# A change to a kernel

A Trainium2 kernel in raw Bass. Each change is traced through the code before it is run; then its result is given, and at the end why.

## The inputs

From the reference program:

~~~python
D_MODEL = 1024
BATCH = 1
SEQ = 512
DEPTH = 2
CHUNK = 64
Q_BLOCK = 128
EPS = 1e-6
NEG_INF = -1e30
MLA_HEADS = 8
QK_NOPE = 64
QK_ROPE = 32
V_HEAD = 64
Q_LORA = 256
KV_LORA = 128
ROPE_THETA = 10000.0
MLA_WIDTH = MLA_HEADS * V_HEAD
POOL_WINDOWS = (2, 4, 8, 16)
POOL_GROUPS = 4
POOL_GROUP_DIM = 64
POOL_WIDTH = POOL_GROUPS * POOL_GROUP_DIM
POOL_MAX_WIN = 16
SGU_BLOCK = 128
SGU_GROUPS = 4
SGU_GROUP_DIM = 64
SGU_WIDTH = SGU_GROUPS * SGU_GROUP_DIM
CONV_K = 3
CONV_WIDTH = 256
N_BRANCH = 4
D_FF = ((8 * D_MODEL + 3 * 256 - 1) // (3 * 256)) * 256
IN_SIZES = (Q_LORA, KV_LORA, QK_ROPE, POOL_WIDTH, SGU_WIDTH, SGU_WIDTH,
            CONV_WIDTH, CONV_WIDTH, CONV_WIDTH, N_BRANCH * D_MODEL)
IN_WIDTH = sum(IN_SIZES)
N_A = DEPTH // 2
N_B = DEPTH - N_A
LEFT_CHUNKS = 8
BAND = (LEFT_CHUNKS + 1) * CHUNK
PAD = LEFT_CHUNKS * CHUNK
D_RNN = D_MODEL
LRU_BLOCKS = 8
LRU_BW = D_RNN // LRU_BLOCKS
CONV_W = 4
LRU_C = 8.0
N_HEADS = 16
HEAD_DIM = D_MODEL // N_HEADS
def setup_inputs(seed=0):
    out = dict(first_inputs(seed))
    for name, value in second_inputs(seed + 1).items():
        if name != "x":
            out[name + "_2"] = value
    return out
def setup_inputs(seed=0):
    import zlib
    import numpy as np
    out = dict(_drawn_inputs(seed))
    spreads = {}
    factors = {'g_cq': 6.738,
     'g_ckv': 4.102,
     'a_norm_2': 4.298,
     'a_conv_b_2': 3.94,
     'a_b_gate_2': 8.0,
     'kv_norm_2': 8.0,
     'k_norm_2': 8.0,
     'b_norm_2': 8.0,
     'b_q_norm_2': 8.0,
     'b_rel_bias_2': 8.0}
    for name, (base, spread) in spreads.items():
        noise = np.random.default_rng([zlib.crc32(name.encode()), seed]).standard_normal(out[name].shape)
        drawn = base * np.exp(spread * noise) if base else spread * noise
        out[name] = __import__('jax').numpy.asarray(drawn.astype(out[name].dtype))
    for name, factor in factors.items():
        out[name] = (out[name] * factor).astype(out[name].dtype)
    return out
~~~

## The kernel

This version passes the check below. Parts that the changes do not touch are left out, as marked.

~~~python
import concourse.bass as bass
from concourse import mybir
from contextlib import ExitStack
F32 = mybir.dt.float32
F32R = mybir.dt.float32r
ALU = mybir.AluOpType
ACT = mybir.ActivationFunctionType
AX = mybir.AxisListType
P = 128
S = 512
D = 1024
DT = D // P
# ... lines 13 to 21 left out
FFN_WINDOWS, FFN_PLAIN = 16, 2
FFN_PAIRS = FFN_WINDOWS - FFN_PLAIN
COPY_G, COPY_R1, COPY_V, COPY_R2 = range(4)
BANK_Q, BANK_G, BANK_V, BANK_R = 4, 5, 6, 7
WSLOTS = 4
# ... lines 27 to 81 left out
def build(nc, xT, w_all, vecs, cossin, win_fix, pool_w, sgu_wT, sgu_b, sgu_g, bias2, outT):
# ... lines 83 to 179 left out
    with ctx:
        ps = ctx.enter_context(nc.psum_tensor("ps", [P, 8, S], F32))
# ... lines 182 to 184 left out
        w_hi_ready, w_lo_ready, w_used, unit_out = sem("w_hi_ready"), sem("w_lo_ready"), sem("w_used"), sem("unit_out")
# ... lines 186 to 220 left out
        g_copy, g_c, g_dmm, g_dout = sem("g_copy"), sem("g_c"), sem("g_dmm"), sem("g_dout")
# ... lines 222 to 287 left out
        def window_unit(l, w, j=0):
            return first_units(l)["ffn"] + 8 + 3 * w + j
        def ffn_pair(l, w):
            return FFN_PAIRS * l + w - FFN_PLAIN
# ... lines 292 to 337 left out
        def _(eng):
# ... lines 339 to 362 left out
            def lows(a, b):
                first, last = -(-a // WSLOTS), b // WSLOTS
                for u in range(a, first * WSLOTS):
                    low(u, u % WSLOTS)
                with eng.Fori(first, last) as i:
                    for s in range(WSLOTS):
                        low(i * WSLOTS + s, s)
                for u in range(last * WSLOTS, b):
# ... lines 371 to 384 left out
            def low_gated(l, w):
                u, q = window_unit(l, w), ffn_pair(l, w)
# ... lines 387 to 433 left out
            for name, u0 in DOUBLE:
                lows(at, u0 + 4)
                pooled(name)
                at = u0 + 4
                if name.startswith("pre_ffn"):
                    l = int(name[-1])
                    lows(at, window_unit(l, FFN_PLAIN))
                    for w in range(FFN_PLAIN, FFN_WINDOWS):
                        low_gated(l, w)
                    at = window_unit(l, FFN_WINDOWS)
# ... lines 444 to 466 left out
        def _(act):
# ... lines 468 to 511 left out
            def tick_and_split(u0, tile):
                for k in range(DT):
                    tick(u0 + k)
# ... lines 515 to 598 left out
            for l in range(L1):
# ... lines 600 to 640 left out
                    i.then_inc(hi_ready, 1)
                for u in range(w0 + 12, w0 + 14):
                    tick(u)
                for k in range(2):
                    act.wait_ge(src_ready, SRC[f"sgu{l}"] + k + 1)
                    nc.scalar.activation(Y_hi[:, 6 + k, :], XS[:, k, :], ACT.Copy).then_inc(hi_ready, 1)
                for u in range(w0 + 14, w0 + U_IN):
                    tick(u)
                for h in range(H1):
                    slot(l, h)
                gate(l, H1 - 1, 0)
                for m, u in enumerate((U["ya"], U["ya"] + 1, U["ya"] + 2, None, U["ya"] + 3, None, None, None)):
                    if u is not None:
                        tick(u)
                    merge_hi(l, m)
                tick(U["out"])
                def post_square(name, u0, k):
                    norm_tile(name, lambda k: Dn[:, k, :], (unit_out, u0), k, None, None)
                def post_root(name, u0, src, ready):
                    nc.scalar.activation(hn[:, 0, 0:1], ones[:, 0:1], ACT.Sqrt)
                    if name.startswith("post_mix"):
                        tick(u0)
                    norm_tile(name, src, ready, DT - 1, None, None)
                    norm_root(name, D, by_token=True)
                    if name.startswith("post_ffn"):
                        tick(u0)
                    tick(u0 + 1)
                for k in range(1, U_OUT):
                    tick(U["out"] + k)
                    post_square(f"post_mix{l}", U["out"], k - 1)
                post_root(f"post_mix{l}", U["ffn"], lambda k: ps[:, (U["out"] + k) % 4, :], (w_used, U["out"]))
                norm(f"pre_ffn{l}", lambda k: X[:, k, :], (x_done, XDONE[f"post_mix{l}"]), D, True, H_dst)
                tick(U["ffn"] + 2)
                tick(U["ffn"] + 3)
                def swish(t, j):
                    e = t + l * FT
                    act.wait_ge(f_lin, e + 1)
                    nc.scalar.activation(fb[:, j % 2, :], fa[:, j % 2, :], ACT.Silu).then_inc(f_act, 1)
                def product_hi(t, j, y):
                    act.wait_ge(src_ready, SRC[f"ffn{l}"] + t + 1)
                    nc.scalar.activation(Y_hi[:, y, :], XS[:, j % 2, :], ACT.Copy).then_inc(hi_ready, 1)
                def tokens_split(k):
                    nc.scalar.activation(T_raw[:, 0:3:2, k, :], X[:, k, :].rearrange("p (h c) -> p h c", c=HS), ACT.Copy,
                                         scale=v(f"pre_ffn{l}", k)).then_inc(t_raw, 1)
                def hi_tokens(t):
                    act.wait_ge(t_sum, l + 1)
                    nc.scalar.activation(T_hi[:, t, :, :], T_raw[:, t, :, :], ACT.Copy).then_inc(t_hi, 1)
                def hi(u):
                    split_weights(u, u)
                def hi_second(w):
                    u = window_unit(l, w)
                    act.wait_ge(*loads(u, u))
                    nc.scalar.activation(w_hi[:, u % WSLOTS, S:UNIT], w_raw[:, u % WSLOTS, S:UNIT], ACT.Copy).then_inc(w_hi_ready, 1)
                def hi_sum(w, o, n):
                    act.wait_ge(g_sum, 4 * ffn_pair(l, w) + n)
                    nc.scalar.activation(G_hi[o][w % 2][:], G_raw[o][w % 2][:], ACT.Copy).then_inc(g_hi, 1)
                def copied(w, which):
                    u, q = window_unit(l, w), ffn_pair(l, w)
                    if which == COPY_G:
                        act.wait_ge(unit_out, u)
                        act.wait_ge(w_used, u + 1)
                    elif which == COPY_R1:
                        act.wait_ge(w_used, u + 2)
                    else:
                        act.wait_ge(g_mm, q * 4 + (1 if which == COPY_V else 2))
                    b = {COPY_G: BANK_G, COPY_V: BANK_V}.get(which, BANK_R)
                    nc.scalar.activation(g_copy_of(which), ps[:, b, 0:HS], ACT.Copy).then_inc(g_copy, 1)
                def gated(w):
                    t, y = 4 + w, 4 * ((1 + w // 4) % 2) + w % 4
                    act.wait_ge(f_lin, t + l * FT + 1)
                    nc.scalar.activation(fb[:, 1, :], fb[:, 0, :], ACT.Silu).then_inc(f_act, 1)
# ... lines 712 to 719 stand in the diff
                    else:
                        hi_second(w + 1)
                    copied(w, COPY_V)
                    hi(window_unit(l, w, 4))
                    if not last:
                        hi_sum(w + 1, S1_, 1)
                        hi_sum(w + 1, S3_, 2)
                        hi(window_unit(l, w, 5))
                    copied(w, COPY_R2)
                    if not last:
# ... lines 730 to 735 stand in the diff
                    if j < 3:
                        tick(U0 + 4 + j)
                    product_hi(j, j, j)
                    if j == 2:
                        tick(U0 + 7)
                    tokens_split(j)
                    if j == 3:
                        tick(U0 + 8)
                        tick(U0 + 9)
                swish(4, 4)
                tick(U0 + 10)
                product_hi(4, 4, 4)
                tick(U0 + 11)
                for t in (3, 0, 1, 2):
                    hi_tokens(t)
                hi_second(FFN_PLAIN)
                swish(5, 5)
                product_hi(5, 5, 5)
                hi(window_unit(l, FFN_PLAIN, 1))
                hi_sum(FFN_PLAIN, S1_, 1)
                hi_sum(FFN_PLAIN, S3_, 2)
                hi_sum(FFN_PLAIN, S2_, 3)
                hi_sum(FFN_PLAIN, S4_, 4)
# ... lines 759 to 765 stand in the diff
                    act.wait_ge(lru_act, 1)
                    nc.scalar.activation(sp[:, 16:24], sp[:, 8:16], ACT.Ln, bias=1.0).then_inc(lru_act, 1)
                for j in (4, 5):
                    tick(U0 + 48 + 2 * j)
                    tick(U0 + 49 + 2 * j)
                    swish(16 + j, j)
                    product_hi(16 + j, j, j)
                for m in range(DT):
                    tick(U0 + 60 + m)
                    if m:
                        post_square(f"post_ffn{l}", U0 + U_FFN - DT, m - 1)
                post_root(f"post_ffn{l}", (l + 1) * U_LAYER, lambda k: Dn[:, k, :], (unit_out, U["ffn"] + U_FFN - DT))
            norm("a_norm", lambda k: X[:, k, :], (x_done, XDONE["post_ffn1"]), D, True, H_dst)
            def rec_hi(k):
                act.wait_ge(src_ready, SRC["rec"] + k + 1)
                nc.scalar.activation(Y_hi[:, k, :], rec[:, k, :], ACT.Copy).then_inc(hi_ready, 1)
            def gates(q):
                if q % 2:
                    act.wait_ge(w_used, U_GATE[q // 2] + 1)
                else:
                    act.wait_ge(lru_mm, q // 2 + 1)
                for n in (2 * q, 2 * q + 1):
                    b = 4 + 2 * (n % 2)
                    nc.scalar.activation(lru_r[:, n, :], ps[:, b, :], ACT.Sigmoid, bias=v("a_bg", 2 * n))
                    i = nc.scalar.activation(lru_i[:, n, :], ps[:, b + 1, :], ACT.Sigmoid, bias=v("a_bg", 2 * n + 1))
                i.then_inc(lru_sig, 1)
            def tap(k):
                act.wait_ge(unit_out, U_REC[k] + 1)
                nc.scalar.activation(tapped(k), recp[:, k, 3:515], ACT.Identity, bias=v("a_conv_b", k), scale=v("a_conv", 24 + k)).then_inc(rec_tap, 1)
            def tanh(ns):
                act.wait_ge(lru_sig, max(ns) // 2 + 1)
                for n in ns:
                    nc.scalar.activation(lru_t[:, n, :], lru_r[:, n, :], ACT.Tanh, scale=sp[:, 32 + n:33 + n]).then_inc(lru_tanh, 1)
            def decay(ns):
                act.wait_ge(lru_tanh, max(ns) + 1)
                for n in ns:
                    nc.scalar.activation(lru_r[:, n, :], lru_r[:, n, :], ACT.Exp, scale=sp[:, 24 + n:25 + n]).then_inc(lru_exp, 1)
            def square(ns):
                for n in ns:
                    act.wait_ge(lru_exp, n + 1)
                    nc.scalar.activation(spare(n) if n >= 4 else lru_u[:, n, :], lru_r[:, n, :], ACT.Square).then_inc(lru_sq, 1)
            def sqrt(ns):
                for n in ns:
                    act.wait_ge(lru_sum, n + 1)
                    nc.scalar.activation(root_of(n), lru_t[:, n, :], ACT.Sqrt).then_inc(lru_root, 1)
            def gelu(n):
                act.wait_ge(gelu_in, n + 1)
                nc.scalar.activation(gelu_g[:, n, :], gelu_g[:, n, :], ACT.Gelu_apprx_tanh).then_inc(gelu_done, 1)
            def lru_hi(k):
                act.wait_ge(src_ready, SRC["lru"] + k + 1)
                nc.scalar.activation(Y_hi[:, k, :], spare(k), ACT.Copy).then_inc(hi_ready, 1)
            tick(B2 + 2)
            for k in range(3):
                tap(k)
            tick(B2 + 3)
            tick(B2 + 4)
            rec_hi(0)
            rec_hi(1)
            tap(3)
            tick(B2 + 5)
            rec_hi(2)
            tap(4)
            tick(B2 + 6)
            rec_hi(3)
            tap(5)
            gates(0)
            tick(B2 + 7)
            rec_hi(4)
            rec_hi(5)
            tap(6)
            tick(B2 + 8)
# ... lines 837 to 879 left out
            def mlp(n, U0):
# ... lines 881 to 915 left out
                def window(i, w, last=False):
# ... lines 917 to 920 left out
                    if last:
# ... lines 922 to 929 left out
                    if not last:
# ... lines 931 to 1036 left out
        def _(pe):
# ... lines 1038 to 1042 left out
            def unit(u, c, out, xh, xl, tiles, free, ready=None, squares=None, step=1, made=lo_ready, by_half=False):
                pe.wait_ge(w_lo_half if by_half else w_lo_ready, u + 1)
                if free is not None:
                    pe.wait_ge(unit_out, free)
                s = c % WSLOTS
                for k in range(tiles):
                    if squares:
                        squares(k)
                    if ready is not None:
                        pe.wait_ge(made, ready + (step * (k + 1)))
                    if by_half and k == tiles // 2:
                        pe.wait_ge(w_lo_ready, u + 1)
                    m = three(out, w_hi[:, s, k * P:(k + 1) * P], w_lo[:, s, k * P:(k + 1) * P], xh(k), xl(k), k == 0, k == tiles - 1)
                m.then_inc(w_used, 1)
# ... lines 1057 to 1066 left out
            def in_pairs(u0, xh, xl, made, ready):
                for u in (u0, u0 + 1):
                    pe.wait_ge(w_lo_ready, u + 1)
                    pe.wait_ge(unit_out, u - 3)
                for k in range(DT):
                    pe.wait_ge(made, ready + k + 1)
                    first = product(u0, k, xh, xl)
                    second = product(u0 + 1, k, xh, xl)
# ... lines 1075 to 1077 left out
            def together(u0, n, xh, xl, ready, summed, wide=5):
                for k in range(wide):
                    pe.wait_ge(hi_ready, ready + k + 1)
                    for u in range(u0, u0 + n):
# ... lines 1082 to 1086 left out
                    for u in range(u0, u0 + n):
                        low_product(u, k, xl)
                for u in (u0, u0 + 1):
# ... lines 1090 to 1094 left out
                product(u0, DT - 1, xh, xl).then_inc(w_used, 1)
                sum_eighth(summed)
                product(u0 + 1, DT - 1, xh, xl).then_inc(w_used, 1)
                for u in range(u0 + 2, u0 + n):
# ... lines 1099 to 1101 left out
            def join_late(u0, n, xh, xl, ready, wide=5, late=1):
                last = u0 + n - 1
                pe.wait_ge(w_lo_ready, last)
                pe.wait_ge(unit_out, last - 4)
                for k in range(wide):
                    pe.wait_ge(lo_ready, ready + k + 1)
                    for u in range(u0, last):
                        product(u, k, xh, xl)
                    if k == late:
                        pe.wait_ge(w_lo_ready, last + 1)
                        pe.wait_ge(unit_out, last - 3)
                        for q in range(late):
                            product(last, q, xh, xl)
                    if k >= late:
                        product(last, k, xh, xl)
                for u in range(u0, u0 + n):
                    for k in range(wide, DT):
                        if u == u0:
# ... lines 1120 to 1122 left out
            Hh, Hl = (lambda k: H_hi[:, k, :]), (lambda k: H_lo[:, k, :])
            Yh, Yl = (lambda k: Y_hi[:, k, :]), (lambda k: Y_lo[:, k, :])
            Mh, Ml = (lambda k: M_hi[:, k, :]), (lambda k: M_lo[:, k, :])
            def gemm(u0, n, xh, xl, tiles=8):
                for u in range(u0, u0 + n):
# ... lines 1128 to 1251 left out
            def slot(l, h):
# ... lines 1253 to 1263 left out
                def gate(b):
                    freed(l, O["g"][b])
                    unit(U["g"][b], U["g"][b], ps[:, bank(O["g"][b]), :], Hh, Hl, 8, None)
# ... lines 1267 to 1317 left out
            for l in range(L1):
                U = first_units(l)
                w0 = U["win"]
                if l:
                    together(w0, 4, Hh, Hl, SPLIT[f"pre_mix{l}"], f"pre_mix{l}")
                    unit(w0 + 4, w0 + 4, ps[:, (w0 + 4) % 4, :], Hh, Hl, DT, w0 + 1, by_half=True)
                else:
                    unit(w0, w0, ps[:, w0 % 4, :], Hh, Hl, 8, None, SPLIT[f"pre_mix{l}"])
                    gemm(w0 + 1, 2, Hh, Hl)
                    norm("pre_mix0")
                    gemm(w0 + 3, 2, Hh, Hl)
                norm(f"cq{l}")
                gemm(w0 + 5, 2, Hh, Hl)
                norm(f"ckv{l}")
                gemm(w0 + 7, 3, Hh, Hl)
# ... lines 1333 to 1338 left out
                gemm(w0 + 10, 2, Hh, Hl)
                pe.wait_ge(layer_loaded, 64 * (l + 1))
                pe.wait_ge(br_vec, 3 * l + 1)
                pe.wait_ge(std_ready, NORMS[f"ckv{l}"][0] + 1)
                for g in (0, 1, 3, 2):
                    r = slice(64 * (g % 2), 64 * (g % 2) + 64)
                    m = MM(ps[r, POOL_BANK[g], :], poolw[r, g // 2, :], (SA, SB)[g % 2][r, g // 2, 16:528], start=True, stop=True)
                m.then_inc(br_mm, 1)
                gemm(w0 + 12, 1, Hh, Hl)
                pe.wait_ge(br_vec, 3 * l + 3)
                for g in range(4):
                    r = slice(64 * (g % 2), 64 * (g % 2) + 64)
                    for n in range(4):
                        m = MM(ps[r, 5 + g // 2, n * P:(n + 1) * P], vnT[:, n, g * 64:(g + 1) * 64], sguw[:, g, :], start=True, stop=True)
                m.then_inc(br_mm, 1)
                gemm(w0 + 13, 1, Hh, Hl)
                pe.wait_ge(lo_ready, SPLIT[f"pool{l}"] + 2)
                project(l, w0 + QK0, 0, 1)
                gemm(w0 + a_unit(14), 2, Hh, Hl)
                u = w0 + UV1
                pe.wait_ge(w_lo_ready, u + 1)
                pe.wait_ge(out_free, N_OUT1 * l + 2)
                for i in range(4):
                    t = slice(i * P, (i + 1) * P)
                    o = ps[:, bank(2 + i), :]
                    MM(o, C_hi[:, 2, t], w_hi[:, u % 4, 0:S], start=True, stop=False)
                    MM(o, C_hi[:, 2, t], w_lo[:, u % 4, 0:S], start=False, stop=False)
                    m = MM(o, C_lo[:, 2, t], w_hi[:, u % 4, 0:S], start=False, stop=True)
                m.then_inc(w_used, 1)
                for h in range(H1):
                    slot(l, h)
                attended(l)
                uo = U["out"]
                in_pairs(uo, Mh, Ml, merged_lo, DT * l)
                gemm(uo + 2, U_OUT - 2, Mh, Ml)
                post_norm(2 * l, f"post_mix{l}")
                together(U["ffn"], 4, Hh, Hl, SPLIT[f"pre_ffn{l}"], f"pre_ffn{l}")
                def slot_part(u, a):
                    n = u % WSLOTS
                    return w_hi[:, n, a * S:(a + 1) * S], w_lo[:, n, a * S:(a + 1) * S]
                def sum_part(w, o):
                    return G_hi[o][w % 2][:], G_lo[o][w % 2][:]
                def window(w):
                    u, q = window_unit(l, w), ffn_pair(l, w)
                    def half_down(d):
                        b, y0 = (U["ffn"] + 2 * (w % 2) + d) % 4, 4 * ((w // 4) % 2)
                        if d == 0:
                            pe.wait_ge(unit_out, u)
                            if w % 4 == 0:
                                pe.wait_ge(lo_ready, SPLIT[f"ffn{l}"] + w + 4)
                        pe.wait_ge(w_lo_ready if d else w_lo_half, u + 3)
                        wh, wl = slot_part(u + 2, d)
                        for k in range(4):
                            r = slice(k * P, (k + 1) * P)
                            m = three(ps[:, b, :], wh[:, r], wl[:, r], Y_hi[:, y0 + k, :], Y_lo[:, y0 + k, :], k == 0, k == 3)
                        m.then_inc(w_used if d else g_dmm, 1)
                    if w < FFN_PLAIN:
                        for j in range(2):
                            unit(u + j, u + j, ps[:, 4 + 2 * w + j, :], Hh, Hl, 8, U["ffn"] + 3)
                        half_down(0)
                        half_down(1)
                        return
                    pe.wait_ge(w_lo_half, u + 2)
                    if w == FFN_PLAIN:
                        pe.wait_ge(unit_out, u - 1)
                        pe.wait_ge(t_lo_v, 4 * l + 4)
                    else:
                        pe.wait_ge(g_c, 2 * q)
                    half_product(BANK_Q, *slot_part(u + 1, 1), *half_of_h(4, 0))
                    pe.wait_ge(w_lo_ready, u + 1)
                    half_product(BANK_G, *slot_part(u, 1), *tokens(3)).then_inc(w_used, 1)
                    pe.wait_ge(unit_out, u)
# ... lines 1411 to 1426 stand in the diff
                for w in range(FFN_WINDOWS):
                    window(w)
                for u in range(u0 + 56, u0 + 60):
                    unit(u, u, ps[:, u % 4, :], Hh, Hl, 8, u - 3)
                for m in range(DT):
                    u = u0 + 60 + m
                    unit(u, u, ps[:, u % 4, :], Yh, Yl, 6, u - 3, None if m else SPLIT[f"ffn{l}"] + 16)
                post_norm(2 * l + 1, f"post_ffn{l}")
            together(B2, 4, Hh, Hl, SPLIT["a_norm"], "a_norm")
            def rec_unit(k):
                unit(U_REC[k], U_REC[k], ps[:, (B2 + k) % 4, :], Hh, Hl, 8, B2 + k - 3, by_half=k == 4)
            def gelu_unit(n):
                if n < 4:
                    pe.wait_ge(unit_out, U_REC[4 + (n - B2) % 4] + 1)
                else:
                    pe.wait_ge(gelu_in, n - 3)
                unit(U_GELU[n], U_GELU[n], ps[:, n % 4, :], Hh, Hl, 8, None)
            def gates(q):
                u = U_GATE[q // 2]
                pe.wait_ge(w_lo_ready, u + 1)
                if q:
                    pe.wait_ge(lru_sig, q)
                else:
                    pe.wait_ge(std_ready, NORMS["a_norm"][0] + 1)
                    pe.wait_ge(src_ready, SRC["rec"] + 4)
                for n in (2 * q, 2 * q + 1):
                    pe.wait_ge(lo_ready, SPLIT["rec"] + n + 1)
                    for e in range(2):
                        c0 = (2 * (n % 4) + e) * P
                        m = three(ps[:, 4 + 2 * (n % 2) + e, :], w_hi[:, u % 4, c0:c0 + P], w_lo[:, u % 4, c0:c0 + P], Y_hi[:, n, :], Y_lo[:, n, :], True, True)
                m.then_inc(w_used if q % 2 else lru_mm, 1)
            for k in (4, 5, 6):
                rec_unit(k)
            gates(0)
            rec_unit(7)
            gates(1)
            gelu_unit(0)
            gates(2)
            gelu_unit(1)
            gates(3)
            for n in range(2, DT):
                gelu_unit(n)
            join_late(UAO, 3, Yh, Yl, SPLIT["lru"])
            gemm(UAO + 3, DT - 3, Yh, Yl)
            def mlp(n, U0):
                def slot_part(c, a):
                    s = c % WSLOTS
                    return w_hi[:, s, a * S:(a + 1) * S], w_lo[:, s, a * S:(a + 1) * S]
                def sum_part(w, o):
                    return E_hi[:, w % 2, o, :], sums_of(E_lo, w, o)[:, 0, :]
                def down(c, a, b, y0, start=True, stop=True):
                    wh, wl = slot_part(c, a)
                    for k in range(4):
                        r = slice(k * P, (k + 1) * P)
                        m = three(ps[:, b, :], wh[:, r], wl[:, r], Y_hi[:, y0 + k, :], Y_lo[:, y0 + k, :], start and k == 0, stop and k == 3)
                    return m
                def window(i, w, plain=False, first=False):
                    u, q = pair_unit(U0, i, w), pair_at(n, i, w)
                    c, y0 = U0, down_tile(w, 0)
                    later = not isinstance(q, int) or q > 0
                    def half_down(d):
                        j = 2 + d // 2
                        if d == 0:
                            pe.wait_ge(unit_out, u)
                            if w % 2 == 0:
                                pe.wait_ge(lo_ready, i * 8 + (SPLIT[f"mlp{n}"] + 4 + 2 * w))
                        pe.wait_ge(w_lo_ready if d % 2 else w_lo_half, u + j + 1)
                        down(c + j, d % 2, d, y0).then_inc(w_used if d % 2 else d_mm, 1)
                    if plain:
                        for j in range(2):
                            unit(u + j, c + j, ps[:, (BANK_Q, BANK_G)[j], :], Hh, Hl, 8, u - 2 if w else None)
                        for d in range(4):
                            half_down(d)
                        return
                    pe.wait_ge(w_lo_half, u + 2)
                    if first:
                        pe.wait_ge(unit_out, u - 2)
                    if later:
# ... lines 1505 to 1517 left out
                    half_down(0)
# ... lines 1519 to 1526 left out
                    half_down(1)
# ... lines 1528 to 1532 left out
                    half_down(2)
                    half_down(3)
                for j in range(4):
                    unit(U0 + j, U0 + j, ps[:, (U0 + j) % 4, :], Hh, Hl, 8, U0 + j - 3, None if j else SPLIT[f"mlp_in{n}"])
# ... lines 1537 to 1545 left out
                for j in range(2):
                    unit(u + j, u + j, ps[:, (BANK_Q, BANK_G)[j], :], Hh, Hl, 8, u - 1)
                pe.wait_ge(unit_out, u)
                pe.wait_ge(w_lo_half, u + 3)
                down(u + 2, 0, 0, 0, stop=False)
                pe.wait_ge(w_lo_ready, u + 3)
                down(u + 2, 1, 1, 0, stop=False).then_inc(w_used, 1)
                pe.wait_ge(lo_ready, SPLIT[f"mlp{n}"] + 32)
                for c, banks in ((u + 3, (2, 3)), (u + 4, (BANK_Q, BANK_G)), (u + 5, (0, 1))):
# ... lines 1555 to 1557 left out
                    down(c, 0, banks[0], 4, start=c < u + 5).then_inc(d_mm, 1)
                    pe.wait_ge(w_lo_ready, c + 1)
                    down(c, 1, banks[1], 4, start=c < u + 5).then_inc(w_used, 1)
# ... lines 1561 to 1587 left out
            unit(UK, UK, ps[:, UK % 4, :], Hh, Hl, 8, UK - 1, SPLIT["kv_norm"])
# ... lines 1589 to 1594 left out
            for t in range(1, 8):
                if t >= 4:
                    pe.wait_ge(hn_sq, t - 3)
                unit(UK + t, UK + t, ps[:, t % 4, :], Hh, Hl, 8, UK + t - 3 if t < 4 else None, squares=between(t))
            for half in range(2):
                for q in range(4):
# ... lines 1601 to 1607 left out
                    for k in range(2):
# ... lines 1609 to 1615 left out
                        for i in range(4):
                            t = slice(i * P, (i + 1) * P)
                            first, last = q == 0 and k == 0, q == 3 and k == 1
# ... lines 1619 to 1621 left out
                            m = MM(o, H_lo[:, 2 * q + k, t], wh, start=False, stop=last)
                    m.then_inc(w_used, 1)
            for t in range(8):
# ... lines 1625 to 1630 left out
                unit(UQ + t, UQ + t, ps[:, 4 + t % 2, :], Hh, Hl, 8, None, SPLIT["b_norm"] if t == 0 else None, squares=between(8 + t))
# ... lines 1632 to 1644 left out
        def _(dve):
# ... lines 1646 to 1767 left out
            def freed(last=False):
                dve.sem_inc(out_free, 1)
                if last:
# ... lines 1771 to 1863 left out
            for l in range(L1):
# ... lines 1865 to 1943 left out
                take(14, 15)
                dve.wait_ge(w_used, w0 + UV1 + 1)
                for i_ in range(4):
                    link(VE.tensor_copy(V1[:, i_, :], ps[:, bank(2 + i_), :]))
                    freed(i_ == 3)
                for h in range(H1):
                    slot(l, h)
                attended(l)
                for k in range(U_OUT - 1):
                    copy_out(U["out"] + k, Dn[:, k, :])
                    if k:
                        add_squares(f"post_mix{l}", k - 1)
                add_squares(f"post_mix{l}", DT - 2)
                dve.sem_inc(sq_added, 1)
                dve.wait_ge(sq_ready, NORMS[f"post_mix{l}"][1] + DT)
                copy_out(U["out"] + DT - 1, Dn[:, DT - 1, :])
                post_norm(2 * l, f"post_mix{l}", f"pre_ffn{l}", f"pre_ffn{l}")
                U0 = U["ffn"]
                def y_low(t, j, y):
                    k0 = SPLIT[f"ffn{l}"] + t + 1
                    dve.wait_ge(src_ready, SRC[f"ffn{l}"] + t + 1)
                    dve.wait_ge(hi_ready, k0)
                    VE.tensor_tensor(Y_lo[:, y, :], XS[:, j % 2, :], f(Y_hi[:, y, :]), ALU.subtract).then_inc(lo_ready, 1)
                    dve.wait_ge(lo_ready, k0)
                def tile(t, u, bg, bu, y):
                    j = t
                    dve.wait_ge(w_used, u + 1)
                    VE.tensor_tensor(fa[:, j % 2, :], ps[:, bg, :], RS[:], ALU.mult).then_inc(f_lin, 1)
                    dve.wait_ge(f_lin, l * FT + t + 1)
                    dve.sem_inc(unit_out, 1)
                    dve.wait_ge(w_used, u + 2)
                    dve.wait_ge(f_act, l * FT + t + 1)
                    link(VE.tensor_tensor(XS[:, j % 2, :], fb[:, j % 2, :], ps[:, bu, :], ALU.mult))
                    dve.sem_inc(unit_out, 1)
                    VE.tensor_tensor(XS[:, j % 2, :], XS[:, j % 2, :], RS[:], ALU.mult).then_inc(src_ready, 1)
                    y_low(t, j, y)
                def plain(t, u, y):
                    tile(t, u, u % 4, (u + 1) % 4, y)
                def down(w, d):
                    m, b = 2 * (w % 4) + d, (U0 + 2 * (w % 2) + d) % 4
                    if d:
                        dve.wait_ge(w_used, window_unit(l, w, 3))
                    else:
                        dve.wait_ge(g_dmm, FFN_WINDOWS * l + w + 1)
                    by, n = (unit_out, window_unit(l, w, 1)) if d else (g_dout, FFN_WINDOWS * l + w + 1)
                    if w < 4:
                        VE.tensor_copy(Dn[:, m, :], ps[:, b, :]).then_inc(by, 1)
                    else:
                        VE.tensor_tensor(Dn[:, m, :], Dn[:, m, :], ps[:, b, :], ALU.add).then_inc(by, 1)
                    if not d:
                        dve.wait_ge(by, n)
                def weight_sum(w, o):
                    u, q = window_unit(l, w), ffn_pair(l, w)
                    second, first = u % WSLOTS, (u + 1) % WSLOTS
                    a21, a22 = w_raw[:, second, 0:S], w_raw[:, second, S:UNIT]
                    a11, a12 = w_raw[:, first, 0:S], w_raw[:, first, S:UNIT]
                    g = {n: G_raw[n][w % 2][:] for n in (S1_, S2_, S4_, S3_)}
                    if q:
                        dve.wait_ge(g_mm, 4 * (q - 1) + {S1_: 1, S3_: 0, S2_: 2, S4_: 3}[o] if q > 1 or o != S3_ else 1)
                    if o == S1_:
                        dve.wait_ge(*loads(u, u))
                        x = VE.tensor_tensor(g[S1_], a21, a22, ALU.add)
                    elif o == S3_:
                        dve.wait_ge(*loads(u + 1, u + 1))
                        x = VE.tensor_tensor(g[S3_], a11, a21, ALU.subtract)
                    elif o == S2_:
                        dve.wait_ge(g_sum, 4 * q + 1)
                        x = VE.tensor_tensor(g[S2_], g[S1_], a11, ALU.subtract)
                    else:
                        dve.wait_ge(g_sum, 4 * q + 3)
                        x = VE.tensor_tensor(g[S4_], a12, g[S2_], ALU.subtract)
# ... lines 2015 to 2021 stand in the diff
                    y_low(t, 0, y)
                def window(w):
                    u, q, last = window_unit(l, w), ffn_pair(l, w), w == FFN_WINDOWS - 1
                    dve.wait_ge(g_copy, 4 * q + 2)
                    VE.tensor_tensor(fa[:, 0, 0:HS], ps[:, BANK_Q, 0:HS], g_copy_of(COPY_R1), ALU.add).then_inc(g_c, 1)
# ... lines 2027 to 2034 stand in the diff
                    dve.wait_ge(g_mm, 4 * q + 3)
# ... lines 2036 to 2047 stand in the diff
                plain(2, U0 + 4, 2)
                token_sums(l, 1)
                plain(3, U0 + 6, 3)
                token_sums(l, 2)
                tile(4, window_unit(l, 0), 4, 5, 4)
                token_sums(l, 3)
                down(0, 0)
                down(0, 1)
                dve.wait_ge(unit_out, window_unit(l, 0, 3))
                low_tokens(l, 3, 1)
                low_tokens(l, 0, 2)
                weight_sum(FFN_PLAIN, S1_)
                tile(5, window_unit(l, 1), 6, 7, 5)
                low_tokens(l, 1, 3)
                weight_sum(FFN_PLAIN, S3_)
                weight_sum(FFN_PLAIN, S2_)
                weight_sum(FFN_PLAIN, S4_)
                down(1, 0)
                down(1, 1)
                dve.wait_ge(unit_out, window_unit(l, 1, 3))
                low_tokens(l, 2, 4)
                if l == 0:
                    link(VE.tensor_scalar(sp[:, 24:32], v("a_lam", 0, 8), -1.0, None, ALU.mult))
                    link(VE.tensor_tensor(sp[:, 0:8], sp[:, 24:32], v("a_lam", 0, 8), ALU.min))
                    VE.tensor_scalar(sp[:, 32:40], sp[:, 24:32], 0.0, None, ALU.max).then_inc(lru_vec, 1)
                    dve.wait_ge(lru_vec, 1)
                for w in range(FFN_PLAIN, FFN_WINDOWS):
                    window(w)
                plain(20, U0 + 56, 4)
                plain(21, U0 + 58, 5)
                for m in range(DT):
                    u = U0 + 60 + m
                    if m == DT - 1:
                        add_squares(f"post_ffn{l}", m - 1)
                    dve.wait_ge(w_used, u + 1)
                    VE.tensor_tensor(Dn[:, m, :], Dn[:, m, :], ps[:, u % 4, :], ALU.add).then_inc(unit_out, 1)
                    dve.wait_ge(unit_out, u + 1)
                    if 0 < m < DT - 1:
                        add_squares(f"post_ffn{l}", m - 1)
                dve.sem_inc(sq_added, 1)
                if l == 0:
                    dve.wait_ge(lru_act, 2)
                    link(VE.tensor_tensor(sp[:, 24:32], sp[:, 16:24], sp[:, 32:40], ALU.add))
                    link(VE.tensor_scalar(sp[:, 32:40], sp[:, 24:32], 8.0, None, ALU.mult))
                    VE.tensor_scalar(sp[:, 24:32], sp[:, 32:40], -1.0, None, ALU.mult).then_inc(lru_vec, 1)
                    dve.wait_ge(lru_vec, 2)
                post_norm(2 * l + 1, f"post_ffn{l}", *(("a_norm", "a_norm") if l == L1 - 1 else (f"pre_mix{l + 1}", f"pre_mix{l + 1}")))
            def rec_out(k):
                dve.wait_ge(w_used, U_REC[k] + 1)
                VE.tensor_tensor(recp[:, k, 3:515], ps[:, (B2 + k) % 4, :], RS[:], ALU.mult).then_inc(unit_out, 1)
                dve.wait_ge(unit_out, U_REC[k] + 1)
                if k == 7:
                    dve.sem_inc(unit_out, 1)
            def conv(k):
                dve.wait_ge(rec_tap, k + 1)
                for j in (2, 1):
                    link(VE.scalar_tensor_tensor(tapped(k), recp[:, k, j:j + S], v("a_conv", 8 * j + k), tapped(k), ALU.mult, ALU.add))
                VE.scalar_tensor_tensor(rec[:, k, :], recp[:, k, 0:S], v("a_conv", k), tapped(k), ALU.mult, ALU.add).then_inc(src_ready, 1)
                dve.wait_ge(src_ready, SRC["rec"] + k + 1)
            def rec_lo(k):
                lo_of("rec", k, Y_lo[:, k, :], rec[:, k, :], Y_hi[:, k, :])
            def gelu_out(n):
                dve.wait_ge(w_used, U_GELU[n] + 1)
                VE.tensor_tensor(gelu_g[:, n, :], ps[:, n % 4, :], RS[:], ALU.mult).then_inc(gelu_in, 1)
                dve.wait_ge(gelu_in, n + 1)
                dve.sem_inc(unit_out, 1)
                if n == 1:
                    dve.sem_inc(unit_out, 1)
            def gated(q):
                dve.wait_ge(lru_sig, q + 1)
                for n in (2 * q, 2 * q + 1):
# ... lines 2119 to 2197 left out
            def mlp(n, U0):
# ... lines 2199 to 2249 left out
                def down(i, w, d):
                    m = 4 * (w % 2) + d
                    if d % 2:
                        dve.wait_ge(w_used, pair_unit(U0, i, w, 2 + d // 2) + 1)
                    else:
                        dve.wait_ge(d_mm, down_half(n, i, w, d))
                    VE.tensor_tensor(X[:, m, :], X[:, m, :], ps[:, d, :], ALU.add).then_inc(unit_out if d % 2 else d_out, 1)
                def downs_end(i, w):
                    dve.wait_ge(d_out, half_out(n, i, w, 0))
                    down(i, w, 2)
                    down(i, w, 3)
                    dve.wait_ge(d_out, half_out(n, i, w, 2))
                    dve.wait_ge(unit_out, pair_unit(U0, i, w, 4))
                def window(i, w, last=False):
                    c11(i, w)
                    if not last:
                        weight_sum(i, w + 1, S1_)
                        weight_sum(i, w + 1, S2_)
                    down(i, w, 0)
                    if not last:
# ... lines 2270 to 2273 left out
                    down(i, w, 1)
# ... lines 2275 to 2278 left out
                    down(i, w, 2)
                    low(i, w, 1)
                    down(i, w, 3)
# ... lines 2282 to 2294 left out
                down(0, 0, 0)
                down(0, 0, 1)
# ... lines 2297 to 2305 left out
                down(0, 1, 0)
                down(0, 1, 1)
# ... lines 2308 to 2314 left out
                window(QUARTERS - 1, 0, last=True)
# ... lines 2316 to 2407 left out
def lay_out(inp):
# ... lines 2409 to 2415 left out
    def unit(parts):
        u = np.zeros((P, UNIT), np.float32)
        at = 0
        for b in parts:
            u[:, at:at + b.shape[1]] = b
            at += b.shape[1]
        units.append(u)
# ... lines 2423 to 2425 left out
    for l in range(L1):
# ... lines 2427 to 2450 left out
        gate, up, down = inp["w_ffn_gate"][l], inp["w_ffn_up"][l], inp["w_ffn_down"][l]
        for j in range(4):
            unit(column(gate, cols(j * P))), unit(column(up, cols(j * P)))
        for n in range(FFN_WINDOWS):
            both = (gate, up) if n < FFN_PLAIN else (up, gate)
# ... lines 2456 to 2458 left out
            unit(column(down, cols(m * P), k4) + column(down, cols((m + 1) * P), k4))
        for j in (20, 21):
            unit(column(gate, cols(j * P))), unit(column(up, cols(j * P)))
        for m in range(DT):
            unit(column(down, cols(m * P), range(16, 22)))
# ... lines 2464 to 2472 left out
    def mlp(l):
        up, down = inp["w_up_2"][l], inp["w_down_2"][l]
        def downs(e, ms):
            for m in ms:
                unit(column(down, cols(m * P), range(4 * e, 4 * e + 4)) + column(down, cols((m + 1) * P), range(4 * e, 4 * e + 4)))
# ... lines 2478 to 2485 left out
        for m in (6, 7):
            unit(column(down, cols(m * P), range(4 * STAGES - 8, 4 * STAGES)))
# ... lines 2488 to 2543 left out
~~~

## The check

Each version is built for the chip and then run in the instruction-level simulator with its race detector on. The run must end, and the outputs must be finite and agree with the reference within bounds. A version can fail by a data race, a semaphore race, a deadlock, NaN or inf, wrong values, a read of memory that it has not written, or a refusal by the build. The simulator fills memory that was never written with NaN and refuses most reads of bytes that still belong to an earlier tile.

## Change 1, to the kernel above

~~~diff
--- before.py
+++ after.py
@@ -712,8 +712,6 @@
                 def window(w):
                     last = w == FFN_WINDOWS - 1
                     copied(w, COPY_G)
-                    if w > FFN_PLAIN:
-                        product_hi(3 + w, 0, 4 * ((1 + (w - 1) // 4) % 2) + (w - 1) % 4)
                     copied(w, COPY_R1)
                     if last:
                         hi(window_unit(l, w, 3))
@@ -730,6 +728,7 @@
                         hi_sum(w + 1, S2_, 3)
                         hi_sum(w + 1, S4_, 4)
                     gated(w)
+                    product_hi(4 + w, 0, 4 * ((1 + w // 4) % 2) + w % 4)
                 U0 = U["ffn"]
                 for j in range(4):
                     swish(j, j)
@@ -759,7 +758,6 @@
                 hi(window_unit(l, FFN_PLAIN, 2))
                 for w in range(FFN_PLAIN, FFN_WINDOWS):
                     window(w)
-                product_hi(19, 0, 3)
                 if l == 0:
                     act.wait_ge(lru_vec, 1)
                     nc.scalar.activation(sp[:, 8:16], sp[:, 0:8], ACT.Exp).then_inc(lru_act, 1)
@@ -1411,16 +1409,16 @@
                     half_product(BANK_R, *slot_part(u + 1, 0), *half_of_h(0, 0)).then_inc(w_used, 1)
                     pe.wait_ge(w_lo_ready, u + 2)
                     half_product(BANK_V, *sum_part(w, S1_), *tokens(0)).then_inc(g_mm, 1)
-                    half_down(0)
                     pe.wait_ge(g_lo, 3 * q + 2)
                     pe.wait_ge(g_copy, 4 * q + 2)
                     half_product(BANK_R, *sum_part(w, S2_), *tokens(1), fresh=False).then_inc(g_mm, 1)
                     pe.wait_ge(g_lo, 3 * q + 3)
                     pe.wait_ge(g_copy, 4 * q + 3)
                     half_product(BANK_V, *sum_part(w, S4_), *half_of_h(4, 1), fresh=False).then_inc(g_mm, 1)
-                    half_down(1)
                     pe.wait_ge(g_copy, 4 * q + 4)
                     half_product(BANK_R, *sum_part(w, S3_), *tokens(2), fresh=False).then_inc(g_mm, 1)
+                    half_down(0)
+                    half_down(1)
                 u0 = U["ffn"]
                 for u in range(u0 + 4, u0 + 8):
                     unit(u, u, ps[:, u % 4, :], Hh, Hl, 8, u - 3, by_half=u == u0 + 4)
@@ -2015,7 +2013,7 @@
                     x.then_inc(g_sum, 1)
                 def finish(w):
                     t, y = 4 + w, 4 * ((1 + w // 4) % 2) + w % 4
-                    dve.wait_ge(unit_out, window_unit(l, w, 3))
+                    dve.wait_ge(unit_out, window_unit(l, w, 2))
                     dve.wait_ge(f_act, l * FT + t + 1)
                     link(VE.tensor_tensor(XS[:, 0, :], fb[:, 1, :], fa[:, 1, :], ALU.mult))
                     VE.tensor_tensor(XS[:, 0, :], XS[:, 0, :], RS[:], ALU.mult).then_inc(src_ready, 1)
@@ -2027,8 +2025,6 @@
                     if not last:
                         weight_sum(w + 1, S1_)
                         weight_sum(w + 1, S3_)
-                    down(w, 0)
-                    if not last:
                         weight_sum(w + 1, S2_)
                         weight_sum(w + 1, S4_)
                     dve.wait_ge(g_copy, 4 * q + 4)
@@ -2036,12 +2032,13 @@
                     VE.tensor_tensor(fa[:, 0, HS:S], ps[:, BANK_V, 0:HS], g_copy_of(COPY_R2), ALU.add).then_inc(g_c, 1)
                     dve.wait_ge(g_c, 2 * q + 2)
                     VE.tensor_tensor(fb[:, 0, :], fa[:, 0, :], RS[:], ALU.mult).then_inc(f_lin, 1)
-                    down(w, 1)
-                    dve.wait_ge(unit_out, u + 1)
                     dve.wait_ge(g_mm, 4 * q + 4)
                     VE.tensor_tensor(fa[:, 1, HS:S], ps[:, BANK_R, 0:HS], g_copy_of(COPY_V), ALU.add).then_inc(unit_out, 1)
                     VE.tensor_tensor(fa[:, 1, 0:HS], ps[:, BANK_R, 0:HS], g_copy_of(COPY_G), ALU.add).then_inc(unit_out, 1)
                     finish(w)
+                    down(w, 0)
+                    down(w, 1)
+                    dve.wait_ge(unit_out, u + 3)
                 plain(0, U0, 0)
                 plain(1, U0 + 2, 1)
                 token_sums(l, 0)
~~~

### Trace

1. Hunks in order.
 - ACT `window`: `product_hi(3+w, ...)` leaves the place after `copied(w, COPY_G)`.
 - ACT: `product_hi(4 + w, 0, ...)` follows `gated(w)` (XS[0], Y_hi, src_ready, hi_ready).
 - ACT: the trailing `product_hi(19, 0, 3)` goes.
 - PE `window`: `half_down(0)`, `half_down(1)` move behind the S3 product (banks 0-3, g_dmm, w_used).
 - DVE `finish`: the unit_out wait goes from j=3 to j=2.
 - DVE `window`: `down(w, 0)` leaves the weight sums.
 - DVE `window`: both downs follow `finish(w)`, and the closing wait is `u + 3`.

2. ACT tile indices. Window 2 now converts tile 6 into y = 4*(1%2)+2 = 6; window 9 tile 13 into 4*(3%2)+1 = 5; window 15 tile 19 into 4*(4%2)+3 = 3, equal to the removed call. Tile 5 is converted before the loop. hi_ready still gets one increment per tile, in order.

3. Does the ACT move deadlock? `product_hi` waits for src_ready from `finish(w)`, which needs f_act (`gated(w)`, earlier on ACT) and g_mm 4q+4 (the S3 product, which needs only COPY_R2, g_copy 4q+4, also earlier on ACT). `y_low` then waits for hi_ready, which `product_hi` supplies before the next `copied(w, COPY_G)`. No cycle. That COPY_G waits for unit_out u+3, now after the downs, and the downs need only work that precedes it.

4. Y reuse. Down windows 4g..4g+3 read half g%2; window 4g+4 rewrites that half. DVE reaches `finish(4g+4)` only after `down(4g+3, 1)` waited `w_used, window_unit(l, w, 3)`, so the matmuls reading Y are done. At w%4 == 0, `lo_ready` SPLIT+w+4 counts tiles through w+3, the product of the previous window. Ordered.

5. S3 on PE formerly followed `half_down(1)` and its `w_lo_ready` u+3 wait. Was that wait covering the low part of S3? The producer in `low_gated` is left out. The remaining `g_lo` 3q+2 and 3q+3 waits precede S3, and ACT converts sums in the order S1, S3, S2, S4, which suggests S3 is covered by an earlier g_lo. No finding rests on this.

6. unit_out inside a window. Formerly: `down(w,1)` gave u+1, the two BANK_R reads u+2 and u+3. Now the BANK_R reads give u+1 and u+2, and `down(w,1)` gives u+3. `finish` needs both `fa[:, 1]` halves, so u+2 is right. The final wait u+3 is right too. `down(w,0)` raises only g_dout.

7. Who else reads the intermediate values? Inside windows PE waits `unit_out, u`, meaning the whole previous window, downs included; banks of window w-2 are free then. The units after the loop use `unit(u, u, ps[:, u % 4, :], ..., u - 3)`. For w = 15, u = u0+53, so the BANK_R reads give u0+54 and u0+55, and `down(15,1)` gives u0+56.
 - u0+56: bank U0%4, free u0+53: window 14 finished. Good.
 - u0+57: bank U0+1, free u0+54. Good, window 14 again.
 - u0+58: bank (U0+2)%4, free u0+55. This is the bank of `half_down(0)` in window 15, b = (U0 + 2*1 + 0)%4.
 - u0+59: bank U0+3, free u0+56, which `down(15,1)` gives. Good.

8. So for u0+58, does u0+55 show that `down(15,0)` has read its bank? Before the change u0+54 was raised by `down(15,1)`, after `down(15,0)`, so it did. Now u0+55 is raised by the second BANK_R read, ahead of `finish(15)` and both downs. The wait holds while DVE still has to read `ps[:, b, :]` into Dn.

9. Could another edge close it? Other waits of `unit` are w_lo_ready u0+59 and its own PE order. The weights for u0+58 come from ACT ticks before `swish(20)`: the last window splits u0+56 and u0+57, and `tick(U0+56)`, `tick(U0+57)` stand before any wait on `plain(20)`. ACT's last tie to DVE is src_ready of tile 19, before the downs. g_dout is not awaited on PE in the printed lines. The bodies of `tick` and the loaders are left out, but nothing printed brings them an event after `down(15,0)`. The Trainium skill's overview says engines run in parallel and synchronise only through semaphores; its PSUM page requires guarding by bank × quadrant. Units 56 and 57 probably give DVE time, yet time is not an order.

10. Other places: BANK_V reuse waits `g_c, 2 * q`; BANK_R reuse waits `unit_out, u`; XS[0] reuse follows hi_ready. These hold. The one finding is the write of bank (U0+2)%4 by unit u0+58 unordered with the read in `down(15, 0)`, in both layers. Values may well be right by timing, so the race detector is expected to object first: a data race in PSUM.

Verdict before the run: it fails with a data race (chance of passing: 9 in 100).

### Result

The version failed with a data race.

~~~text
PsumBankConflict: PSUM bank conflict (core 0): PE WRITE(ps) and the earlier DVE READ(ps) both use PSUM bank 3, partitions 0-31, and nothing orders them: the earlier instruction is DVE instruction #598 and engine PE is only synchronized with DVE instructions through #596.
Prior Instruction I-21771 : DVE TensorTensor wait:S[g_dmm]>=16 out=[dt.float32@Dn_84_set+3072:[[4096, 128], [1, 512]]] in=[dt.float32@Dn_84_set+3072:[[4096, 128], [1, 512]], dt.float32@ps_set+1536:[[4096, 128], [1, 512]]] op=AluOpType.add  update:S[g_dout]++1
Current Instruction I-9673 :  PE Matmult wait:S[unit_out]>=132 out=[dt.float32@ps_set+1536:[[4096, 128], [1, 512]]] in=[dt.float32r@H_hi_53_set:[[4096, 128], [1, 512]], dt.float32r@w_hi_50_set+3072:[[4096, 128], [1, 128]]] start_tensor_calc=True stop_tensor_calc=False tile_size=(128, 128) tile_position=(0, 0) 
~~~

## Trying a fix

Steps 7 and 8 found it: unit 135 (`u0` = 77, plus 58) waits `unit_out` 132, while `down(15, 0)`, waiting `g_dmm` 16, still reads bank 3. A repair must order that read first; count 133 from `down(15, 1)` does, leaving the moves intact.

~~~diff
--- before.py
+++ after.py
@@ -1426,5 +1426,5 @@
                     window(w)
                 for u in range(u0 + 56, u0 + 60):
-                    unit(u, u, ps[:, u % 4, :], Hh, Hl, 8, u - 3)
+                    unit(u, u, ps[:, u % 4, :], Hh, Hl, 8, u - 2 if u == u0 + 58 else u - 3)
                 for m in range(DT):
                     u = u0 + 60 + m
~~~

Count `u0 + 56` comes from `down(15, 1)`, which follows DVE's `g_dout` wait for `down(15, 0)`, so both bank reads precede unit `u0 + 58`. That down needs only `half_down(1)`, earlier on PE, so no cycle arises. Units 56, 57 and 59 keep sufficient waits. No semaphore count changes and both layers share the line. What remains is a fault in the left-out loader or Pool lines after layer 0's windows, which seems unlikely. Chance of passing: 90 in 100.

The patched version passed the check.

The run confirms that count `u0 + 56` orders the bank's last read before unit `u0 + 58`; the patched version was not run on a chip. The patch cures the fault and keeps every move. It gives up the overlap of unit `u0 + 58` with `down(15, 1)`, an order unit `u0 + 59` already had. "That down needs only `half_down(1)`" is false: on DVE it also follows `finish(15)`, which waits for `f_act`; the PE and ACT work for that also comes earlier. The printed code shows no further place to mend.

## Why change 1 failed

The deciding rule is the Trainium skill's PSUM page: engines sharing a bank × quadrant must be semaphore-guarded. Before the change `down(15, 1)` raised `unit_out` to u0+54, after `down(15, 0)`, so unit u0+58's wait for u0+55 protected the read. A chip would be exposed too: overlap is an unarbitrated collision, and an early write destroys the partial sum.

The trace in hindsight. Steps 7 to 9 decided it and named the exact pair. One slip: step 3 says S3 "needs only COPY_R2", but PE reaches it in order after `g_lo` 3q+2 and 3q+3 and `g_copy` 4q+2 and 4q+3; the conclusion stands. Step 5 rests on the left-out body of `low_gated` and a guess; the patched version passes with that S3 order unchanged, so the simulator saw no fault there. Step 9's claim about which ticks supply u0+58 rests on the left-out `tick`; PE being synchronised only through #596 agrees that nothing covers the read. Step 10's "in both layers" follows from the shared code, but the failing run reported layer 0 only.

To carry over. When accesses to a buffer, or increments of a shared counter, are moved past one another, recompute which accesses each fixed threshold now covers, including in code after the loop that reuses the buffer.
